# A change to a kernel

A Trainium2 kernel in raw Bass. Each change is traced through the code before it is run; then its result is given, and at the end why.

## The inputs

From the reference program:

~~~python
D_MODEL = 1024
BATCH = 1
SEQ = 256
DEPTH = 1
A_HEADS = 8
A_HEAD_DIM = 64
IDX_HEADS = 8
IDX_DIM = 32
TOPK_MAX = 256
Q_BLOCK = 128
REL_BUCKETS = 32
REL_MAX_DIST = 128
B_HEADS = 4
B_KEY_DIM = 128
B_VAL_DIM = 128
CHUNK = 64
N_EXPERTS = 32
TOP_K = 4
D_FF = 1024
SWIGLU_LIMIT = 7.0
SWIGLU_ALPHA = 1.702
EXPERT_BLOCK = 256
EPS = 1e-6
A_WIDTH = A_HEADS * A_HEAD_DIM
B_WIDTH = B_HEADS * B_VAL_DIM
IN_SPLITS = (A_WIDTH, A_WIDTH, A_WIDTH,
             IDX_HEADS * IDX_DIM, IDX_HEADS, IDX_DIM,
             B_HEADS * B_KEY_DIM, B_HEADS * B_KEY_DIM,
             B_WIDTH, B_WIDTH,
             D_MODEL, D_MODEL)
IN_WIDTH = sum(IN_SPLITS)
kernel_name = "hybrid_dsa_hgrn2_moe_block"
_drawn_inputs = setup_inputs
def setup_inputs(seed: int = 0) -> dict:
    key = jax.random.key(seed)
    ks = jax.random.split(key, 18)
    nrm = jax.random.normal
    f32 = jnp.float32
    return {
        "x": nrm(ks[0], (BATCH, SEQ, D_MODEL), f32),
        "w_in": nrm(ks[1], (DEPTH, D_MODEL, IN_WIDTH), f32) * D_MODEL ** -0.5,
        "w_up_a": nrm(ks[2], (DEPTH, A_WIDTH, D_MODEL), f32) * A_WIDTH ** -0.5,
        "w_up_b": nrm(ks[3], (DEPTH, B_WIDTH, D_MODEL), f32) * B_WIDTH ** -0.5,
        "w_out": nrm(ks[4], (DEPTH, D_MODEL, D_MODEL), f32) * D_MODEL ** -0.5,
        "norm_mix": 1.0 + 0.1 * nrm(ks[5], (DEPTH, D_MODEL), f32),
        "norm_ffn": 1.0 + 0.1 * nrm(ks[6], (DEPTH, D_MODEL), f32),
        "norm_final": 1.0 + 0.1 * nrm(ks[7], (D_MODEL,), f32),
        "hgrn_norm": 1.0 + 0.1 * nrm(ks[8], (DEPTH, B_HEADS, B_VAL_DIM), f32),
        "lb_logits": 0.5 * nrm(ks[9], (DEPTH + 1, B_HEADS * B_KEY_DIM), f32),
        "rel_bias": 0.5 * nrm(ks[10], (REL_BUCKETS, A_HEADS), f32),
        "w_router": nrm(ks[11], (DEPTH, D_MODEL, N_EXPERTS), f32) * D_MODEL ** -0.5,
        "b_router": 0.01 * nrm(ks[12], (DEPTH, N_EXPERTS), f32),
        "w_gu": nrm(ks[13], (DEPTH, N_EXPERTS, D_MODEL, 2 * D_FF), f32) * D_MODEL ** -0.5,
        "b_gu": 0.01 * nrm(ks[14], (DEPTH, N_EXPERTS, 2 * D_FF), f32),
        "w_down": nrm(ks[15], (DEPTH, N_EXPERTS, D_FF, D_MODEL), f32) * D_FF ** -0.5,
        "b_down": 0.01 * nrm(ks[16], (DEPTH, N_EXPERTS, D_MODEL), f32),
    }
def setup_inputs(seed=0):
    import zlib
    import numpy as np
    out = dict(_drawn_inputs(seed))
    spreads = {}
    factors = {'b_gu': 8.0, 'b_down': 8.0}
    for name, (base, spread) in spreads.items():
        noise = np.random.default_rng([zlib.crc32(name.encode()), seed]).standard_normal(out[name].shape)
        drawn = base * np.exp(spread * noise) if base else spread * noise
        out[name] = __import__('jax').numpy.asarray(drawn.astype(out[name].dtype))
    for name, factor in factors.items():
        out[name] = (out[name] * factor).astype(out[name].dtype)
    return out
~~~

## The kernel

This version passes the check below. Parts that the changes do not touch are left out, as marked.

~~~python
import math
from contextlib import ExitStack
import numpy as np
import concourse.bass as bass
from concourse import mybir
F32 = mybir.dt.float32
F32R = mybir.dt.float32r
I32 = mybir.dt.int32
U32 = mybir.dt.uint32
ALU = mybir.AluOpType
ACT = mybir.ActivationFunctionType
AX = mybir.AxisListType
P = 128
D, S = 1024, 256
NT = S // P
NJ = D // P
AH, AD = 8, 64
IH, ID = 8, 32
TOPK = min(256, S // 4)
BH, BD = 4, 128
NE, TOP_K, FF = 32, 4, 1024
BUCKETS, MAX_DIST = 32, 128
EPS = 1e-6
LIMIT, ALPHA = 7.0, 1.702
SLOTS = 64
# ... lines 26 to 32 left out
IN_COLS = {"iq": 1536, "aq": 0, "ak": 512, "av": 1024, "bq": 1832, "bf": 2344, "bi": 2856,
           "bg": 3368, "ga0": 3880, "ga1": 4392, "gb0": 4904, "gb1": 5416}
ORDER = ["iq", "aq", "ak", "av", "bq", "bf", "bi", "bg", "ga0", "ga1", "gb0", "gb1"]
# ... lines 36 to 38 left out
CHUNK = 4096
HALF = CHUNK // 2
N_PRE = len(ORDER) + 4
RAW = 3
SPLIT = 6
UP_A, UP_B, OUT0, OUT1 = range(len(ORDER), N_PRE)
# ... lines 45 to 70 left out
def shape_constants():
    i = np.arange(P)
    cols = np.full((P, 1), -0.5, np.float32)
    consts = np.concatenate([
        np.eye(P), i[:, None] < i[None, :], np.ones((P, P)),
        np.where(i[None, :] <= i[:, None], 0.0, NONCAUSAL),
        np.broadcast_to(np.arange(S + SLOTS), (P, S + SLOTS)), cols,
# ... lines 78 to 88 left out
def build(nc, x, w_in, w_up_a, w_up_b, w_out, norm_mix, norm_ffn, norm_final, hgrn_norm, lb_logits,
          rel_bias, w_router, b_router, w_gu, b_gu, w_down, b_down, consts, levels, onehot, out):
    ctx = ExitStack()
    with ctx:
        def sb(name, words, dt=F32, parts=P):
            return ctx.enter_context(nc.sbuf_tensor(name, [parts, words], dt))
        def sem(name):
            return ctx.enter_context(nc.semaphore(name))
# ... lines 97 to 122 left out
        qk_region, silu_g = qk_silu[:, 0:3072], qk_silu[:, 3072:CHUNK]
# ... lines 124 to 130 left out
        psum = ctx.enter_context(nc.psum_tensor("psum", [P, 8, 512], F32))
        rel_rows = nc.dram_tensor("rel_rows", (AH, SHIFTS, PITCH + 1), F32)
        def banks(a, b):
            return psum[:, a:b, :].rearrange("p b n -> p (b n)")
        ident, before, ones, noncausal = (cst[:, i * P:(i + 1) * P] for i in range(4))
# ... lines 136 to 151 left out
        crossT = qk_region[:, 1024:1536].rearrange("p (h t) -> p h t", h=BH)
# ... lines 153 to 158 left out
        hq, hk, hf, hprod = (hg[:, i * 1024:(i + 1) * 1024] for i in range(4))
        y_b_high, y_b_low = hg_r[:, 0:1024], hg_r[:, 1024:2048]
# ... lines 161 to 185 left out
        minus_half = take(1)
        lb0, lb1, lbm, lb, lb_rest = (take(BH) for _ in range(5))
        tiny_lb = tiny[:, at[0] - 5 * BH:at[0] - 3 * BH]
        g_hgrn = take(BH)
# ... lines 190 to 192 left out
        o_ss, o_rs = take(NT * BH), take(NT * BH)
# ... lines 194 to 233 left out
        y_a_low_ready, y_b_high_ready, y_b_low_ready = (
            sem("y_a_low_ready"), sem("y_b_high_ready"), sem("y_b_low_ready"))
        evacuated = [sem("evacuated0"), sem("evacuated1")]
        rel_done, rel_row_ready = sem("rel_done"), sem("rel_row_ready")
        sig_ready = sem("sig_ready")
        score_mm, relu_ready, masks_ready, bias_ready = (
            sem("score_mm"), sem("relu_ready"), sem("masks_ready"), sem("bias_ready"))
        logits_mm, logits_ready, max_ready, exp_ready, probs_ready = (
            sem("logits_mm"), sem("logits_ready"), sem("max_ready"), sem("exp_ready"), sem("probs_ready"))
        probsT_mm, probsT_ready, ya_mm, ya_ready = (
            sem("probsT_mm"), sem("probsT_ready"), sem("ya_mm"), sem("ya_ready"))
# ... lines 245 to 253 stand in the diff
        ffn_gain_in, gu_bias_in, down_bias_in, final_gain_in = (
            sem(n) for n in ("ffn_gain_in", "gu_bias_in", "down_bias_in", "final_gain_in"))
        h2T_ready, h2T_ready_act = sem("h2T_ready"), sem("h2T_ready_act")
        h2_ready, h2T_mm, router_mm, router_max, router_exp, sel_ready, pos_mm = (
            sem(n) for n in ("h2_ready", "h2T_mm", "router_mm", "router_max",
                             "router_exp", "sel_ready", "pos_mm"))
        table_ready, last_trip_ready = sem("table_ready"), sem("last_trip_ready")
        h2_ready_act, wr_ready, pick0_ready = sem("h2_ready_act"), sem("wr_ready"), sem("pick0_ready")
# ... lines 262 to 299 left out
        def _(sp):
            for r in range(NT):
                sp.dma_start(xr[:, r, :], x[0, r * P:(r + 1) * P, :]).then_inc(x_in[r], 16)
            for n in range(SPLIT):
                s = slot_of(n)
                if n == RAW:
                    sp.wait_ge(rel_row_ready, 1)
                    sp.dma_start(rel_rows.ap(), rel_row.unsqueeze(1).broadcast_to([AH, SHIFTS, PITCH + 1])).then_inc(
# ... lines 308 to 322 left out
                c0 = IN_COLS[ORDER[n]]
                w = IDX_W if n == 0 else 512
                sp.dma_start(slot_in(n), w_in_v[:, :, c0:c0 + w]).then_inc(w_loaded[s], 16)
            for n in range(SPLIT, OUT0):
                s = slot_of(n)
                for half in range(2):
# ... lines 329 to 332 left out
                    if n < len(ORDER):
                        c0, j0 = IN_COLS[ORDER[n]], 4 * half
# ... lines 335 to 342 left out
                        sp.wait_ge(w_used[RAW - 1], turn_of(SPLIT - 1))
                        sp.dma_start(slot4(slot_of(OUT0 + c)), out_v[:, 4 * c:4 * c + 4, :]).then_inc(
                            w_loaded[slot_of(OUT0 + c)], 16)
            def load_chunk(e, p, c):
                src = gu_v[bass.ds(e, 1), :, 2 * c:2 * c + 2, :].rearrange("e p j n -> (e p) j n")
                sp.dma_start(homes[GU_HOME[p][c]].rearrange("p (j n) -> p j n", j=2), src).then_inc(gu_loaded[p][c // 2], 16)
            def load_pair(e, p, n):
                src = gu_v[bass.ds(e, 1), :, 4 * n:4 * n + 4, :].rearrange("e p j n -> (e p) (j n)")
                sp.dma_start(gu_pair[p][n], src).then_inc(gu_loaded[p][n], 16)
# ... lines 352 to 358 stand in the diff
            load_chunk(0, 0, 3)
            sp.wait_ge(merge_mm, NJ // 2)
            load_chunk(0, 0, 1)
            load_down(1, 1, 0)
            sp.wait_ge(merged_low_ready, NJ // 2)
            load_chunk(1, 1, 0)
            sp.wait_ge(w_used[slot_of(OUT0)], turn_of(SPLIT - 1) + 1)
            load_chunk(0, 0, 2)
# ... lines 367 to 453 left out
        def _(pe):
            mm = nc.tensor.matmul
            def transposes(src, bank0, done):
                for r in range(NT):
# ... lines 458 to 460 left out
                    dst = banks(bank0 + 2 * r, bank0 + 2 * r + 2).rearrange("p (j t) -> p j t", j=NJ)
# ... lines 462 to 469 left out
            def half_T(n, half):
                (high, low), b = split_parts(n, IN_FORM), 2 * (n % 2) + half
                for c in range(2):
                    dst = psum[:, b, c * S:(c + 1) * S]
                    cols = slice((2 * half + c) * P, (2 * half + c + 1) * P)
# ... lines 475 to 482 left out
            def half_tok(n, half):
                (high, low), b = split_parts(n, IN_FORM), 2 * (n % 2) + half
                rows = slice(half * P, (half + 1) * P)
                for j in range(NJ):
                    mm(psum[:, b, :], hT_high[:, j, rows], high[:, j, :], start=(j == 0), stop=False)
                    mm(psum[:, b, :], hT_low[:, j, rows], high[:, j, :], start=False, stop=False)
                if half == 0:
                    low_part(n)
                for j in range(NJ):
                    last = mm(psum[:, b, :], hT_high[:, j, rows], low[:, j, :], start=False, stop=(j == NJ - 1))
                return last
            def rows_T(n, half, amid=None):
                high, low = split_parts(n, IN_FORM)
                rows = range(4 * half, 4 * half + 4)
                dst = [psum[:, 2 * (n % 2) + c // 2, (c % 2) * S:(c % 2 + 1) * S] for c in range(4)]
                for c in range(4):
                    cols = slice(c * P, (c + 1) * P)
                    for j in rows:
                        mm(dst[c], high[:, j, cols], hT_high[:, j, :], start=(j == 0 and c % 2 == 0), stop=False,
                           skip_group_check=True)
                        mm(dst[c], high[:, j, cols], hT_low[:, j, :], start=False, stop=False, skip_group_check=True)
                    if c == 0 and amid:
                        amid()
                low_part(n, half)
                for c in range(4):
                    cols = slice(c * P, (c + 1) * P)
                    for j in rows:
# ... lines 510 to 516 stand in the diff
                    toks, dst = slice(r * P, (r + 1) * P), psum[:, 2 * (n % 2) + r, :]
# ... lines 518 to 523 stand in the diff
                    for j in rows:
                        last = mm(dst, hT_high[:, j, toks], low[:, j, :], start=False, stop=(j == NJ - 1),
                                  skip_group_check=True)
                return last
            def project(n, half, amid=None):
                if half == 0 or n >= SPLIT:
                    pe.wait_ge(high_ready, parts_before(n) + half + 1)
                if half == 0 and n >= 2:
                    pe.wait_ge(evacuated[n % 2], n // 2)
                if n < SPLIT:
                    last = half_tok(n, half) if ORDER[n] == "av" else half_T(n, half)
# ... lines 535 to 541 stand in the diff
                mm(psum[:, 7, :], idx_region[:, 512:640], idx_region[:, 512:1024], start=True, stop=True)
            pe.wait_ge(ident_in, 16)
            transposes(lambda r: (xn_ready, r + 1), 0, xT_done)
            pe.wait_ge(rel_in, 32)
            mm(psum[0:AH, 7, 0:PITCH + 1], rel_sb, oh_dist, start=True, stop=True).then_inc(rel_done, 1)
            pe.wait_ge(hT_ready, NT)
            pe.wait_ge(w_loaded[slot_of(0)], 16)
            w0 = slot_in(0)
            for m in range(2):
# ... lines 551 to 560 left out
            def scores(r):
                keys = (r + 1) * P
                for m in range(2):
                    for g in range(4):
                        rows = slice(g * ID, (g + 1) * ID)
                        last = mm(psum[:, 4 + g, m * keys:(m + 1) * keys], iqT[rows, m, r * P:(r + 1) * P],
                                  ik4[rows, 0:keys], start=True, stop=True)
                last.then_inc(score_mm, 1)
            def logits(r):
                keys = (r + 1) * P
                for m in range(4):
                    for a in range(2):
                        rows = slice(a * AD, (a + 1) * AD)
                        dst = banks(4, 8)[:, (4 * a + m) * keys:(4 * a + m + 1) * keys]
                        last = mm(dst, qT[rows, m, r * P:(r + 1) * P], kT[rows, m, 0:keys], start=True, stop=True)
                last.then_inc(logits_mm, 1)
            def probs_T(rnd):
                dst = banks(4, 6).rearrange("p (g q) -> p g q", q=P)
# ... lines 579 to 583 left out
            def values():
                dst = banks(4, 6).rearrange("p (m q) -> p m q", m=4)
                for h in range(AH):
                    rows = slice((h % 2) * AD, (h % 2 + 1) * AD)
                    cols = slice(h * AD, (h + 1) * AD)
                    at = 4 * (h % 2) + h // 2
                    mm(dst[rows, h // 2, :], v_a[:, 0, cols], pT0[:, at, :], start=True, stop=False)
                    last = mm(dst[rows, h // 2, P:S], v_a[:, 1, cols], pT1[:, at, :], start=False, stop=True)
                last.then_inc(ya_mm, 1)
            def diagonal():
                pe.wait_ge(hgrn_ready, 1)
                dst = banks(6, 8).rearrange("p (g t) -> p g t", t=P)
                for g in range(BH * NT):
                    for n in range(4):
                        block, cols = slice(32 * n, 32 * n + 32), slice(g * P + 32 * n, g * P + 32 * n + 32)
                        last = mm(dst[block, g, block], hk[:, cols], hq[:, cols], start=True, stop=True)
                last.then_inc(diag_mm, 1)
            def level(l):
                pe.wait_ge(level_ready, l + 1)
                dst = psum[:, 6 + l % 2, :]
                if l == LEVELS - 2:
                    for g in range(BH * NT):
                        for n in range(2):
                            at = g * P + 64 * n
                            last = mm(dst[64 * n:64 * n + 32, g * 64 + 32 * n:g * 64 + 32 * n + 32], hk[:, at:at + 32],
                                      hq[:, at + 32:at + 64], start=True, stop=True)
                elif l < LEVELS - 2:
                    for g in range(BH * NT):
                        for n in range(4):
                            cols = slice(g * P + 32 * n, g * P + 32 * n + 32)
                            odd = hq[:, cols].rearrange("p (n a l) -> p a n l", a=2, l=1 << l)[:, 1]
                            last = mm(dst[32 * n:32 * n + 32, g * 64 + 16 * n:g * 64 + 16 * n + 16], hk[:, cols], odd,
                                      start=True, stop=True)
                elif l < LEVELS:
                    for g in range(BH * NT):
                        odd = hq[:, g * P:(g + 1) * P].rearrange("p (n a l) -> p a n l", a=2, l=1 << l)[:, 1]
                        keys = P if l < LEVELS - 1 else P // 2
                        last = mm(dst[0:keys, g * 64:(g + 1) * 64], hk[:, g * P:g * P + keys], odd, start=True, stop=True)
                else:
                    for h in range(BH):
                        last = mm(dst[:, h * P:(h + 1) * P], hk[:, h * S:h * S + P], hq[:, h * S + P:(h + 1) * S],
# ... lines 625 to 651 left out
            project(7, 0, amid=diagonal)
# ... lines 653 to 681 left out
            for h in range(BH):
                cols = slice(h * P, (h + 1) * P)
# ... lines 684 to 686 left out
            last.then_inc(o_mm, 1)
            project(11, 1)
            def up(n, m, y_high, y_low):
                high, low = split_parts(n, UP_FORM)
                dst = psum[:, m // 2, (m % 2) * S:(m % 2 + 1) * S]
                cols = slice(m * P, (m + 1) * P)
                tok = [slice(k * S, (k + 1) * S) for k in range(4)]
# ... lines 694 to 699 left out
            pe.wait_ge(o_normed, 1)
            ob = hq.rearrange("p (r h e) -> p r h e", r=NT, h=BH)
            dst = banks(6, 8).rearrange("p (h t) -> p h t", h=BH)
            for h in range(BH):
                for r in range(NT):
                    last = nc.tensor.transpose(dst[:, h, r * P:(r + 1) * P], ob[:, r, h, :], ident)
            last.then_inc(yb_mm, 1)
            pe.wait_ge(ya_ready, 1)
            pe.wait_ge(y_a_low_ready, 1)
            pe.wait_ge(high_ready, parts_before(UP_A) + 2)
            low_part(UP_A, 1)
            pe.wait_ge(evacuated[0], len(ORDER) // 2)
            for m in range(NJ):
                if m == NJ // 2:
                    pe.wait_ge(evacuated[1], len(ORDER) // 2)
                last = up(UP_A, m, y_a_high, y_a_low)
# ... lines 716 to 722 stand in the diff
            halves = [(r, half) for r in range(NT) for half in range(2)]
            def residual():
                pe.wait_ge(x_parts_ready, 3)
                for r, half in halves:
                    cols = slice(r * D + half * 512, r * D + (half + 1) * 512)
                    mm(psum[:, 4 + 2 * r + half, :], ident_r, x_high[:, cols], start=True, stop=False,
                       skip_group_check=True)
                    last = mm(psum[:, 4 + 2 * r + half, :], ident_r, x_low[:, cols], start=False, stop=True,
                              skip_group_check=True)
                last.then_inc(y_mm, 1)
            for m in range(NJ):
# ... lines 734 to 737 left out
                last = up(UP_B, m, y_b_high, y_b_low)
                if m % 2:
                    last.then_inc(merge_mm, 1)
            def h2_transposes(r):
                dst = banks(2 * r, 2 * r + 2).rearrange("p (j t) -> p j t", j=NJ)
# ... lines 743 to 761 left out
            def out_product(r, half, c):
                dst, toks, cols = psum[:, 4 + 2 * r + half, :], slice(r * P, (r + 1) * P), slice(half * 512, (half + 1) * 512)
# ... lines 764 to 792 left out
            for n in range(4):
                rows = slice(32 * n, 32 * n + 32)
                mm(psum[rows, 1, 0:3 * NE], before[:, rows], sel_pad, start=True, stop=False, skip_group_check=True)
            for n in range(4):
                rows = slice(32 * n, 32 * n + 32)
                mm(psum[rows, 1, NE:3 * NE], ones[:, rows], sel[:, 0, :].unsqueeze(1).broadcast_to([P, 2, NE]),
                   start=False, stop=False, skip_group_check=True)
            for n in range(4):
                rows = slice(32 * n, 32 * n + 32)
                last = mm(psum[rows, 1, 2 * NE:3 * NE], ones[:, rows], sel[:, 1, :], start=False, stop=True,
# ... lines 803 to 816 left out
            def combine(r, half):
                rows = slice(half * SLOTS, (half + 1) * SLOTS)
                return mm(psum[:, 4 + 2 * r + half, :], combT_sb[rows, r * P:(r + 1) * P], y_sb[rows, :],
# ... lines 820 to 839 left out
            def gate_up_bias(i):
                pe.wait_ge(comb_ready, i + 1)
                for b in range(2):
                    for half in range(2):
                        rows = slice((2 * b + half) * NE, (2 * b + half + 1) * NE)
                        mm(psum[half * 64:half * 64 + 64, b, :], which_expert[rows, :],
                           bias_gu[rows, :].rearrange("p (m h q) -> p h m q", h=2, q=4)[:, half],
# ... lines 847 to 953 left out
            for r, half in halves:
                rows = slice((2 * r + half) * NE, (2 * r + half + 1) * NE)
                mm(psum[:, 4 + 2 * r + half, :], gatesT_sb[rows, r * P:(r + 1) * P], bias_dn[rows, :],
# ... lines 957 to 961 left out
        def _(act):
# ... lines 963 to 966 left out
            f(row_max[0][:, 1:2], row_max[0][:, 0:1], ACT.Square)
# ... lines 968 to 970 left out
            for r in range(NT):
                act.wait_ge(x_in[r], 16)
                f(junk, xr[:, r, :], ACT.Square, accum_out=ss[:, r:r + 1]).then_inc(squares, 1)
                act.wait_ge(squares, r + 1)
            for dst, src in [
                (tiny_lb, lb_logits), (g_hgrn, hgrn_norm),
# ... lines 977 to 980 left out
            def take_high(n, half=0):
                s = slot_of(n)
                if n < SPLIT:
                    act.wait_ge(w_loaded[s], 16 * turn_of(n))
                    f(slot_r[high_slot(n)][:, :], ring[:, s, :], ACT.Copy).then_inc(high_ready, 1)
                else:
                    act.wait_ge(half_loaded[s][half], 16 * half_turn(n))
                    words = slice(half * HALF, (half + 1) * HALF)
                    f(slot_r[high_slot(n)][:, words], ring[:, s, words], ACT.Copy).then_inc(high_ready, 1)
            for r in range(NT):
                act.wait_ge(hT_ready, r + 1)
                cols = slice(r * P, (r + 1) * P)
                f(hT_high[:, :, cols], hT[:, :, cols], ACT.Copy).then_inc(hT_high_ready, 1)
# ... lines 994 to 1001 left out
            def proj(n):
                return banks(2 * (n % 2), 2 * (n % 2) + 2)
# ... lines 1004 to 1006 left out
            f(qk_region[:, 0:1024], proj(1), ACT.Copy).then_inc(evacuated[1], 1)
            act.wait_ge(score_mm, 1)
            f(work[:, :], banks(4, 8), ACT.Relu, scale=ID ** -0.5).then_inc(relu_ready, 1)
            take_high(4)
            chunk_done(2)
            f(kT, proj(2).rearrange("p (m t) -> p m t", m=4), ACT.Copy).then_inc(evacuated[0], 1)
            act.wait_ge(score_mm, 2)
            f(work0[:, :].rearrange("p (g k) -> p g k", g=4), psum[:, 4:8, 0:2 * P], ACT.Relu,
              scale=ID ** -0.5).then_inc(relu_ready, 1)
            take_high(5)
            chunk_done(3)
            f(va_region[:, :], proj(3), ACT.Copy).then_inc(evacuated[1], 1)
# ... lines 1019 to 1021 left out
            f(hq, proj(4), ACT.Sigmoid).then_inc(sig_ready, 1)
# ... lines 1023 to 1025 left out
            f(hf, proj(5), ACT.Sigmoid).then_inc(evacuated[1], 1)
# ... lines 1027 to 1034 left out
            f(vb_region, proj(6), ACT.Copy).then_inc(evacuated[0], 1)
            take_high(8, 1)
            def copy_probsT(rnd):
                act.wait_ge(probsT_mm, rnd + 1)
                src = banks(4, 6).rearrange("p (h s q) -> p h s q", h=4, s=2)
                f(pT0[:, 4 * rnd:4 * rnd + 4, P:S], src[:, :, 0, :], ACT.Copy)
                f(pT1[:, 4 * rnd:4 * rnd + 4, :], src[:, :, 1, :], ACT.Copy).then_inc(probsT_ready, 1)
            chunk_done(7)
            f(silu_g, proj(7), ACT.Sigmoid).then_inc(sig_ready, 1)
# ... lines 1044 to 1052 left out
            f(pT0[:, :, 0:P], banks(4, 6).rearrange("p (h q) -> p h q", h=AH), ACT.Copy).then_inc(probsT_ready, 1)
# ... lines 1054 to 1056 left out
            f(y_a_high, banks(4, 6), ACT.Copy).then_inc(ya_ready, 1)
            for g in range(4):
                act.dma_start(bias_gu[g * NE:(g + 1) * NE, :], b_gu[0][:, (g // 2) * FF:(g // 2 + 1) * FF]).then_inc(
                    gu_bias_in, 16)
            act.dma_start(g_ffn, norm_ffn[0].rearrange("(p j) -> p j", j=NJ)).then_inc(ffn_gain_in, 16)
            chunk_done(9)
            f(sig_a[:, 1024:2048], proj(9), ACT.Sigmoid).then_inc(evacuated[1], 1)
            take_high(11, 0)
            take_high(11, 1)
            chunk_done(10)
            f(sig_b[:, 0:1024], proj(10), ACT.Sigmoid).then_inc(evacuated[0], 1)
            take_high(12, 0)
            take_high(12, 1)
            act.wait_ge(o_mm, 1)
            f(hk, banks(6, 8), ACT.Square).then_inc(o_squared, 1)
            act.dma_start(wr_sb, w_router[0].rearrange("(p j) e -> p (j e)", j=NJ)).then_inc(router_w_in, 16)
# ... lines 1073 to 1080 stand in the diff
                f(out_high_words[c][:, words], ring[:, slot_of(OUT0 + c), words], ACT.Copy).then_inc(high_ready, 1)
            act.wait_ge(w_loaded[slot_of(OUT0)], 16 * (turn_of(SPLIT - 1) + 1))
            out_w_to_high(0, 0)
            out_w_to_high(0, 1)
            f(ident_r, ident, ACT.Copy).then_inc(x_parts_ready, 1)
            act.wait_ge(x_back, 32)
            f(x_high, work[:, :], ACT.Copy).then_inc(x_parts_ready, 1)
            for b in range(NJ // 2):
                act.wait_ge(merge_ready, b + 1)
                f(merged_high[:, 2 * b:2 * b + 2, :], sig_a[:, b * 512:(b + 1) * 512].rearrange("p (m t) -> p m t", m=2),
                  ACT.Copy).then_inc(merged_high_ready, 1)
# ... lines 1092 to 1095 left out
            def copy_h2T(r):
                act.wait_ge(h2T_mm, 2 * r + 2)
                f(h2T[:, 4:8, r * P:(r + 1) * P], psum[:, 2 * r + 1, :].rearrange("p (j t) -> p j t", j=4),
                  ACT.Copy).then_inc(h2T_ready_act, 1)
            for n in range(2 * NT):
# ... lines 1101 to 1103 left out
                if n % 2 == 0:
                    f(h2[:, n // 2, :, 0:64], psum[:, 4 + n, :].rearrange("p (q j) -> p j q", j=NJ),
                      ACT.Copy).then_inc(h2_ready_act, 1)
# ... lines 1107 to 1110 left out
                f(work0[:, 512:1024], psum[:, 4 + n, :], ACT.Square, scale=D ** -0.5,
# ... lines 1112 to 1114 left out
            f(xg_sb, psum[:, 3, :], ACT.Copy).then_inc(xg_rows_ready, 1)
# ... lines 1116 to 1122 left out
            def item(i, last=False):
                act.wait_ge(gate_ready, i + 1)
                f(sig_sb, gate_sb, ACT.Sigmoid, scale=ALPHA).then_inc(sigm_ready, 1)
                act.wait_ge(actT_mm, i + 1)
                f(actT_sb, psum[:, 2, :], ACT.Copy).then_inc(actT_ready, 1)
                act.wait_ge(combT_mm, i + 1)
                f(combT_sb, psum[:, 0, 0:NT * P], ACT.Copy).then_inc(combT_ready, 1)
                if not last:
                    act.wait_ge(xg_mm, i + 2)
                    f(xg_sb, psum[:, 3, :], ACT.Copy).then_inc(xg_rows_ready, 1)
                act.wait_ge(y_mm, i + 2)
                f(y_sb, psum[:, 2, :], ACT.Copy).then_inc(y_ready, 1)
# ... lines 1135 to 1139 left out
            for n in range(2 * NT):
                act.wait_ge(all_mm, n + 1)
                f(hg[:, n * 512:(n + 1) * 512], psum[:, 4 + n, :], ACT.Square, scale=D ** -0.5,
                  accum_out=ms[:, n:n + 1]).then_inc(final_ss, 1)
            for r in range(NT):
                act.wait_ge(gained, 2 * (r + 1))
                act.wait_ge(final_rs, r + 1)
                f(out_sb[:, r, 512:D], out_sb[:, r, 512:D], ACT.Copy, scale=rs[:, r:r + 1]).then_inc(out_ready_act, 1)
# ... lines 1148 to 1150 left out
        def _(dve):
            v = nc.vector
            steps = [0]
            def link(ins):
                steps[0] += 1
                ins.then_inc(dve_step, 1)
                dve.wait_ge(dve_step, steps[0])
            def bc(ap, shape):
                return ap.broadcast_to(shape)
# ... lines 1160 to 1164 left out
            for r in range(NT):
                dve.wait_ge(xT_done, r + 1)
                v.tensor_tensor(hT[:, :, r * P:(r + 1) * P], banks(2 * r, 2 * r + 2).rearrange("p (j t) -> p j t", j=NJ),
                                bc(g_mix.unsqueeze(2), [P, NJ, P]), ALU.mult).then_inc(hT_ready, 1)
# ... lines 1169 to 1171 left out
            link(v.tensor_tensor(lbm, lb0, lb1, ALU.max))
            v.tensor_tensor(lb0, lb0, lbm, ALU.subtract)
            v.tensor_tensor(lb1, lb1, lbm, ALU.subtract).then_inc(lb_shifted, 1)
            for r in range(NT):
                dve.wait_ge(hT_high_ready, r + 1)
                cols = slice(r * P, (r + 1) * P)
                v.tensor_tensor(hT_low[:, :, cols], hT[:, :, cols], hT_high[:, :, cols].bitcast(F32),
                                ALU.subtract).then_inc(hT_low_ready, 1)
            def take_low(n, half=0):
                dve.wait_ge(high_ready, parts_before(n) + half + 1)
                words = slice(0, CHUNK) if n < SPLIT else slice(half * HALF, (half + 1) * HALF)
                v.tensor_tensor(slot_r[slot_of(n)][:, words], ring[:, slot_of(n), words],
                                slot_r[high_slot(n)][:, words].bitcast(F32), ALU.subtract).then_inc(low_ready, 1)
            take_low(1)
            dve.wait_ge(lb_exp, 1)
            link(v.tensor_tensor(lbm, lb0, lb1, ALU.add))
            link(v.reciprocal(lbm, lbm))
            link(v.tensor_tensor(lb, lb0, lbm, ALU.mult))
            v.tensor_scalar(lb_rest, lb, -1.0, 1.0, ALU.mult, ALU.add)
            def proj(n):
                return banks(2 * (n % 2), 2 * (n % 2) + 2)
# ... lines 1193 to 1197 left out
            def top_keys(n, r, sc, relu, between=None):
                dve.wait_ge(relu_ready, n)
                link(v.tensor_scalar(sc, relu[:, 0, :], w_idx[:, r, 0:1], None, ALU.mult))
                for at in range(1, IH):
                    h = 4 * (at % 2) + at // 2
                    link(v.scalar_tensor_tensor(sc, relu[:, at, :], w_idx[:, r, h:h + 1], sc, ALU.mult, ALU.add))
                own = sc[:, r * P:(r + 1) * P]
                link(v.tensor_tensor(own, own, noncausal, ALU.add))
                for k in range(TOPK // 8):
                    if k == 5 and between:
                        take_low(between)
                    link(v.max(top8, sc))
                    link(v.match_replace(sc, top8, sc, TAKEN))
                link(v.tensor_scalar(sc, sc, TAKEN, DROPPED, ALU.not_equal, ALU.mult))
                v.tensor_tensor(own, own, noncausal, ALU.add).then_inc(masks_ready, 1)
# ... lines 1213 to 1223 left out
            v.scalar_tensor_tensor(hq, proj(4), BD ** -0.5, hq, ALU.mult, ALU.mult).then_inc(evacuated[0], 1)
            take_low(6, 0)
            take_low(6, 1)
            def biased_logits(n, r, bias):
# ... lines 1228 to 1230 left out
                v.scalar_tensor_tensor(probs[r], banks(4, 8)[:, 0:AH * keys].rearrange("p (h s) -> p h s", h=AH),
                                       AD ** -0.5, bias, ALU.mult, ALU.add).then_inc(logits_ready, 1)
            def row_maxima(n, r):
                dve.wait_ge(logits_ready, n + 1)
                link(v.tensor_reduce(row_max[r], probs[r], AX.X, ALU.max))
# ... lines 1236 to 1240 left out
            for h in range(BH):
                fh = hf[:, h * S:(h + 1) * S]
                last = v.tensor_scalar(fh, fh, lb_rest[:, h:h + 1], lb[:, h:h + 1], ALU.mult, ALU.add)
            link(last)
            v.tensor_scalar(hk, hf, -1.0, 1.0, ALU.mult, ALU.add).then_inc(hgrn_ready, 1)
# ... lines 1246 to 1250 left out
            link(v.tensor_tensor(mixT, banks(6, 8).rearrange("p (g t) -> p g t", t=P),
                                 bc(ident.unsqueeze(1), [P, BH * NT, P]), ALU.mult))
            v.tensor_tensor(hq, hq, hf, ALU.mult).then_inc(level_ready, 1)
# ... lines 1254 to 1256 left out
            products = hf
            def next_level(l, products):
                dve.wait_ge(level_mm, l + 1)
                size = 1 << l
                if l == LEVELS:
                    v.tensor_copy(crossT, psum[:, 6 + l % 2, :].rearrange("p (h t) -> p h t", h=BH)).then_inc(mix_ready, 1)
# ... lines 1263 to 1265 left out
                data = psum[:, 6 + l % 2, :].rearrange("p (g n l) -> p g n l", g=BH * NT, l=size)
                n = 64 // size
                if l == LEVELS - 2:
                    for k in range(2):
                        keys = slice(64 * k, 64 * k + 32)
                        v.copy_predicated(odd[keys, :, k], bc(mask.unsqueeze(1), [P, BH * NT, n, size])[keys, :, k],
                                          data[keys, :, k])
                else:
                    keys = P if l < LEVELS - 1 else P // 2
                    v.copy_predicated(odd[0:keys], bc(mask.unsqueeze(1), [P, BH * NT, n, size])[0:keys], data[0:keys])
                pairs = products.rearrange("p (n a) -> p n a", a=2)
                nb = 512 // size
                q2 = hq.rearrange("p (n a l) -> p n a l", a=2, l=size)
                k2 = hk.rearrange("p (n a l) -> p n a l", a=2, l=size)
                grown = hprod[:, offset[0]:offset[0] + nb]
                offset[0] += nb
                v.tensor_tensor(q2[:, :, 1, :], q2[:, :, 1, :], bc(pairs[:, :, 0:1], [P, nb, size]), ALU.mult)
                v.tensor_tensor(grown, pairs[:, :, 0], pairs[:, :, 1], ALU.mult)
                v.tensor_tensor(k2[:, :, 0, :], k2[:, :, 0, :], bc(pairs[:, :, 1:2], [P, nb, size]),
# ... lines 1285 to 1287 left out
            def normalise(n, r):
                keys = (r + 1) * P
                dve.wait_ge(exp_ready, n)
                link(v.reciprocal(den[r], den[r]))
                v.tensor_tensor(probs[r], probs[r], bc(den[r].unsqueeze(2), [P, AH, keys]),
# ... lines 1293 to 1298 left out
            v.tensor_tensor(silu_g, proj(7), silu_g, ALU.mult).then_inc(evacuated[1], 1)
# ... lines 1300 to 1304 left out
            take_low(10, 0)
            products = next_level(4, products)
            take_low(10, 1)
            products = next_level(5, products)
            dve.wait_ge(ya_ready, 1)
            v.tensor_tensor(y_a_low, banks(4, 6), y_a_high.bitcast(F32), ALU.subtract).then_inc(y_a_low_ready, 1)
            take_low(11, 0)
            products = next_level(6, products)
            take_low(11, 1)
# ... lines 1314 to 1334 stand in the diff
                v.tensor_tensor(out_low_words[c][:, words], ring[:, slot_of(OUT0 + c), words],
                                out_high_words[c][:, words].bitcast(F32), ALU.subtract).then_inc(low_ready, 1)
            for n in range(2):
                dve.wait_ge(evacuated[n], len(ORDER) // 2)
            for b in range(NJ // 2):
                cols = slice(b * 512, (b + 1) * 512)
                if b < NJ // 2 - 1:
                    dve.wait_ge(up_a_mm, b + 1)
                else:
# ... lines 1344 to 1350 left out
            def merged_to_low(b):
                m = slice(2 * b, 2 * b + 2)
# ... lines 1353 to 1355 left out
                v.tensor_tensor(merged_low[:, m, :], sig_a[:, b * 512:(b + 1) * 512].rearrange("p (m t) -> p m t", m=2),
                                merged_high[:, m, :].bitcast(F32), ALU.subtract).then_inc(merged_low_ready, 1)
            dve.wait_ge(up_a_ready, NJ // 2)
            for b in range(NJ // 2):
                cols = slice(b * 512, (b + 1) * 512)
                dve.wait_ge(merge_mm, b + 1)
                link(v.tensor_tensor(merge_b, psum[:, b, :], sig_b[:, cols], ALU.mult))
                v.tensor_tensor(sig_a[:, cols], merge_b, sig_a[:, cols], ALU.add).then_inc(merge_ready, 1)
# ... lines 1364 to 1372 left out
            v.tensor_tensor(wr3, wr3, bc(g_ffn.unsqueeze(2), [P, NJ, NE]), ALU.mult).then_inc(wr_ready, 1)
            def route(r):
                dve.wait_ge(router_mm, r + 1)
                dve.wait_ge(rs_ready, NT + r + 1)
                link(v.scalar_tensor_tensor(r_logits[:, r, :], psum[:, 2 * r, 0:NE], rs[:, r:r + 1], router_b,
                                            ALU.mult, ALU.add))
                link(v.max(r_top[:, r, :], r_logits[:, r, :]))
                link(v.max_index(itiny[:, r * 8:(r + 1) * 8], r_top[:, r, :], r_logits[:, r, :]))
                link(v.tensor_tensor(choice[:, r], bc(iota[:, 0:NE].unsqueeze(1), [P, TOP_K, NE]),
                                     bc(itiny[:, r * 8:r * 8 + TOP_K].unsqueeze(2), [P, TOP_K, NE]), ALU.is_equal))
                v.tensor_reduce(sel[:, r, :], choice[:, r].rearrange("p k e -> p e k"), AX.X, ALU.add).then_inc(sel_ready, 1)
# ... lines 1384 to 1387 left out
            def rows_out(r):
                dve.wait_ge(out_mm, 2 * r + 2)
                stream = psum[:, 5 + 2 * r, :].rearrange("p (q j) -> p j q", j=NJ)
                for tiles in (slice(0, 4), slice(4, 8)):
# ... lines 1392 to 1403 left out
            link(v.tensor_scalar(pos, sel, -1.0e4, 1.0e4, ALU.mult, ALU.add))
            dve.wait_ge(pos_mm, 1)
            link(v.tensor_tensor(pos, pos, psum[:, 1, 0:NT * NE].rearrange("p (r e) -> p r e", r=NT), ALU.add))
# ... lines 1407 to 1412 left out
            link(v.tensor_scalar(n_over, counts, float(SLOTS), None, ALU.is_gt))
            for c in range(2, S // SLOTS):
                link(v.scalar_tensor_tensor(n_over, counts, float(c * SLOTS), n_over, ALU.is_gt, ALU.add))
            link(v.tensor_tensor_scan(cum, n_over, sel_pad[:, NT * NE:], 0.0, ALU.add, ALU.add))
            link(v.tensor_scalar(odd_steps, iota[0:1, 0:S * TOP_K // SLOTS:2], cum[0:1, NE - 1:NE], None, ALU.is_lt))
            link(v.tensor_reduce(half_over, odd_steps, AX.X, ALU.add))
            v.tensor_scalar(table[0:1, 2 * TAB:2 * TAB + 1], half_over, float(NE // 2 - 1), None,
                            ALU.add).then_inc(last_trip_ready, 1)
            link(v.tensor_scalar(table[0:1, 2 * TAB + 1:2 * TAB + 2], half_over, 2.0, float(NE - 3), ALU.mult, ALU.add))
            g_rows = g_ffn.rearrange("p (h c) -> p c h", h=2)
            def rows_to_columns(n):
                dve.wait_ge(gather_mm, n)
                v.tensor_tensor(xgT_sb.rearrange("p (c h s) -> p c h s", c=4, h=2),
                                psum[:, 3, :].rearrange("p (c h s) -> p c h s", c=4, h=2),
                                bc(g_rows.unsqueeze(3), [P, 4, 2, SLOTS]), ALU.mult).then_inc(xg_ready, 1)
            rows_to_columns(1)
            dve.wait_ge(router_exp, 1)
            link(v.reciprocal(r_den, r_den))
            link(v.tensor_tensor(r_gate, r_gate, bc(r_den.unsqueeze(2), [P, NT, TOP_K]), ALU.mult))
            for r in range(NT):
                last = v.tensor_tensor(choice_g[:, r], choice[:, r], bc(r_gate[:, r, :].unsqueeze(2), [P, TOP_K, NE]),
                                       ALU.mult)
            link(last)
            for r in range(NT):
                last = v.tensor_reduce(gates[:, r, :], choice_g[:, r].rearrange("p k e -> p e k"), AX.X, ALU.add)
            link(last)
            v.tensor_copy(gates4, bc(gates.unsqueeze(2), [P, NT, 4, NE])).then_inc(gates_ready, 1)
# ... lines 1440 to 1449 left out
            def combine_one_hots(i, first=False):
                e, s0 = (i, 0) if first else item_of(i)
                dve.wait_ge(y_mm, i + 1)
                for r in range(NT):
                    v.tensor_scalar(comb[:, r, :].rearrange("p (a s) -> p a s", a=2),
                                    bc(iota[:, bass.ds(s0, SLOTS)].unsqueeze(1), [P, 2, SLOTS]),
                                    pos[:, r, bass.ds(e, 1)], gates[:, r, bass.ds(e, 1)], ALU.is_equal, ALU.mult)
                v.tensor_copy(which_expert, bc(expert_ident[:, bass.ds(e, 1)], [P, SLOTS])).then_inc(comb_ready, 1)
            def item(t, p, first=False, last_one=False):
# ... lines 1459 to 1465 left out
                if last_one or (first and p == 0):
# ... lines 1467 to 1471 left out
                    v.scalar_tensor_tensor(act_sb.rearrange("p (q m) -> p m q", q=4),
                                           lin_sb.rearrange("p (m q) -> p m q", q=4), 1.0,
                                           sig_sb.rearrange("p (m q) -> p m q", q=4), ALU.add,
# ... lines 1475 to 1484 left out
                v.scalar_tensor_tensor(lin_sb, lin_sb, 1.0, gate_sb, ALU.add, ALU.mult).then_inc(moe_dve, 1)
# ... lines 1486 to 1492 left out
            cum_row = bc(cum[0:1, :].unsqueeze(1), [1, over, NE])
            link(v.tensor_tensor(over_le, cum_row, bc(iota[0:1, 0:over].unsqueeze(2), [1, over, NE]), ALU.is_le))
            link(v.tensor_reduce(over_e, over_le, AX.X, ALU.add))
            link(v.tensor_tensor(over_le, over_le, cum_row, ALU.mult))
            link(v.tensor_reduce(over_before, over_le, AX.X, ALU.max))
            link(v.tensor_tensor(over_before, iota[0:1, 0:over], over_before, ALU.subtract))
            link(v.tensor_scalar(over_before, over_before, 1.0, float(S // SLOTS - 1), ALU.add, ALU.min))
            link(v.tensor_scalar(over_none, over_e, float(NE), float(S // SLOTS), ALU.is_equal, ALU.mult))
            link(v.tensor_tensor(over_before, over_before, over_none, ALU.max))
# ... lines 1502 to 1514 left out
            for n in range(2 * NT):
                dve.wait_ge(final_ss, n + 1)
                cols = slice((n % 2) * 512, (n % 2 + 1) * 512)
# ... lines 1518 to 1525 left out
        def _(pool):
            g = nc.gpsimd
            steps = [0]
            def root(dst, src, width, n, done):
                g.tensor_scalar(src, src, 1.0 / width, EPS, ALU.mult, ALU.add).then_inc(pool_step, 1)
                steps[0] += 1
                pool.wait_ge(pool_step, steps[0])
                g.tensor_tensor(dst, src, minus_half.broadcast_to([P, n]), ALU.pow).then_inc(done, 1)
            g.memset(row_max[0][:, 0:1], 0.0)
            g.memset(idx_region[:, 512:1024], 0.0).then_inc(cell_zero, 1)
            g.memset(minus_half, -0.5).then_inc(half_set, 1)
            pool.wait_ge(half_set, 1)
            for r in range(NT):
                pool.wait_ge(squares, r + 1)
                root(rs[:, r:r + 1], ss[:, r:r + 1], D, 1, rs_ready)
            pool.wait_ge(bias_in, 16 * 2 * P // SHIFTS)
            for n, (sc, bias, keys) in enumerate(((score1, bias1, S), (score0, bias0, P))):
                pool.wait_ge(masks_ready, n + 1)
                g.tensor_tensor(bias, bias, sc.unsqueeze(1).broadcast_to([P, AH, keys]), ALU.add).then_inc(bias_ready, 1)
            pool.wait_ge(o_squares, 1)
            root(o_rs, o_ss, BD, NT * BH, o_rs_ready)
            pool.wait_ge(x_parts_ready, 2)
            g.tensor_tensor(x_low, work[:, :], x_high.bitcast(F32), ALU.subtract).then_inc(x_parts_ready, 1)
            pool.wait_ge(y_mm, 1)
            g.memset(combT_sb, 0.0).then_inc(combT_ready, 1)
            pool.wait_ge(out_mm, 2 * NT)
            g.memset(y_sb, 0.0).then_inc(y_ready, 1)
            def mean_root(r, done):
                g.tensor_scalar(ms[:, 2 * r:2 * r + 1], ms[:, 2 * r:2 * r + 1], ms[:, 2 * r + 1:2 * r + 2], EPS,
                                ALU.add, ALU.add).then_inc(pool_step, 1)
                steps[0] += 1
                pool.wait_ge(pool_step, steps[0])
                g.tensor_tensor(rs[:, r:r + 1], ms[:, 2 * r:2 * r + 1], minus_half, ALU.pow).then_inc(done, 1)
# ... lines 1559 to 1566 left out
def kernel(**inputs):
# ... lines 1568 to 1571 left out
    arrays["in_lb_logits"] = np.ascontiguousarray(
        inputs["lb_logits"].reshape(2, BH, P).transpose(2, 0, 1).reshape(P, 2 * BH))
# ... lines 1574 to 1583 left out
~~~

## The check

Each version is built for the chip and then run in the instruction-level simulator with its race detector on. The run must end, and the outputs must be finite and agree with the reference within bounds. A version can fail by a data race, a semaphore race, a deadlock, NaN or inf, wrong values, a read of memory that it has not written, or a refusal by the build. The simulator fills memory that was never written with NaN and refuses most reads of bytes that still belong to an earlier tile. The race detector takes semaphore waits and drains, with what follows from them, as order. Queue order serves between TensorE's matmuls and transposes, except in the row-tile case below; on another engine it does not order a compute instruction's write after an earlier compute instruction's read, whatever the distance. It also counts as data races, when nothing orders them, two engines on one PSUM bank and 32-partition quadrant, reads included; two matmuls from different row tiles of one tiling mode into one bank and quadrant; and two Pool instructions in which different Q7 cores both read or both write the same 16 partitions, the cores being counted from each operand's start partition. A wait on an engine's compute instruction covers its earlier compute instructions. Most reads of SBUF or PSUM bytes last written under another tensor's name are refused, padding included.

## Change 1, to the kernel above

~~~diff
--- before.py
+++ after.py
@@ -245,9 +245,8 @@
         lb_shifted, lb_exp, dve_step = sem("lb_shifted"), sem("lb_exp"), sem("dve_step")
         hgrn_ready, diag_mm, level_ready, level_mm, mix_ready = (
             sem("hgrn_ready"), sem("diag_mm"), sem("level_ready"), sem("level_mm"), sem("mix_ready"))
-        o_mm, o_squared, o_squares, o_rs_ready, o_normed, yb_mm, yb_ready = (
-            sem(n) for n in ("o_mm", "o_squared", "o_squares", "o_rs_ready", "o_normed",
-                             "yb_mm", "yb_ready"))
+        o_mm, o_gated, o_squared, o_squares, o_rs_ready, o_normed, yb_mm = (
+            sem(n) for n in ("o_mm", "o_gated", "o_squared", "o_squares", "o_rs_ready", "o_normed", "yb_mm"))
         up_a_mm, up_a_ready = sem("up_a_mm"), sem("up_a_ready")
         merge_mm, merge_ready, out_mm = sem("merge_mm"), sem("merge_ready"), sem("out_mm")
         merged_high_ready, merged_low_ready = sem("merged_high_ready"), sem("merged_low_ready")
@@ -352,7 +351,7 @@
             def load_down(e, p, c):
                 src = down_v[bass.ds(e, 1), :, 4 * c:4 * c + 4, :].rearrange("e p m n -> (e p) m n")
                 sp.dma_start(slot4(DOWN_HOME[p][c]), src).then_inc(down1_loaded if c else down0_loaded[p], 16)
-            sp.wait_ge(yb_ready, 1)
+            sp.wait_ge(o_gated, 1)
             load_down(0, 0, 1)
             sp.wait_ge(half_used[slot_of(UP_A)][1], half_turn(UP_A))
             load_chunk(0, 0, 0)
@@ -510,7 +509,7 @@
                         last = mm(dst[c], low[:, j, cols], hT_high[:, j, :], start=False, stop=(j == NJ - 1),
                                   skip_group_check=True)
                 return last
-            def rows_tok(n, half):
+            def rows_tok(n, half, amid=None):
                 high, low = split_parts(n, IN_FORM)
                 rows = range(4 * half, 4 * half + 4)
                 for r in range(NT):
@@ -518,6 +517,8 @@
                     for j in rows:
                         mm(dst, hT_high[:, j, toks], high[:, j, :], start=(j == 0), stop=False, skip_group_check=True)
                         mm(dst, hT_low[:, j, toks], high[:, j, :], start=False, stop=False, skip_group_check=True)
+                    if r == 0 and amid:
+                        amid()
                 low_part(n, half)
                 for r in range(NT):
                     toks, dst = slice(r * P, (r + 1) * P), psum[:, 2 * (n % 2) + r, :]
@@ -535,7 +536,8 @@
                     if half:
                         last.then_inc(w_used[slot_of(n)], 1)
                 else:
-                    last = rows_tok(n, half) if ORDER[n] == "bi" else rows_T(n, half, amid)
+                    rows = rows_tok if ORDER[n] in ("bi", "bg") else rows_T
+                    last = rows(n, half, amid)
                     last.then_inc(half_used[slot_of(n)][half], 1)
             pe.wait_ge(cell_zero, 1)
             for _ in range(4):
@@ -716,7 +718,6 @@
                 if m % 2 and m < NJ - 1:
                     last.then_inc(up_a_mm, 1)
             last.then_inc(half_used[slot_of(UP_A)][1], 1)
-            pe.wait_ge(y_b_high_ready, 1)
             pe.wait_ge(y_b_low_ready, 1)
             pe.wait_ge(high_ready, parts_before(UP_B) + 2)
             low_part(UP_B, 1)
@@ -1073,8 +1074,10 @@
             take_high(13, 0)
             chunk_done(11)
             f(sig_b[:, 1024:2048], proj(11), ACT.Sigmoid).then_inc(evacuated[1], 1)
-            act.wait_ge(yb_ready, 1)
-            f(y_b_high, hf, ACT.Copy).then_inc(y_b_high_ready, 1)
+            act.wait_ge(yb_mm, 1)
+            for h in range(BH):
+                cols = slice(h * S, (h + 1) * S)
+                f(y_b_high[:, cols], banks(6, 8)[:, cols], ACT.Copy, scale=g_hgrn[:, h:h + 1]).then_inc(y_b_high_ready, 1)
             take_high(13, 1)
             def out_w_to_high(c, part):
                 words = slice(part * HALF, (part + 1) * HALF)
@@ -1314,21 +1317,21 @@
             next_level(7, products)
             take_low(12, 0)
             take_low(12, 1)
+            dve.wait_ge(o_mm, 1)
+            v.tensor_tensor(hq, banks(6, 8), silu_g, ALU.mult).then_inc(o_gated, 1)
             dve.wait_ge(o_squared, 1)
             v.tensor_reduce(o_ss, hk.rearrange("p (g e) -> p g e", e=BD), AX.X, ALU.add).then_inc(o_squares, 1)
+            dve.wait_ge(o_gated, 1)
             dve.wait_ge(o_rs_ready, 1)
             o3 = hq.rearrange("p (g e) -> p g e", e=BD)
-            v.tensor_tensor(o3, banks(6, 8).rearrange("p (g e) -> p g e", e=BD),
-                            bc(o_rs.unsqueeze(2), [P, NT * BH, BD]), ALU.mult).then_inc(o_normed, 1)
+            v.tensor_tensor(o3, o3, bc(o_rs.unsqueeze(2), [P, NT * BH, BD]), ALU.mult).then_inc(o_normed, 1)
             take_low(13, 0)
-            dve.wait_ge(yb_mm, 1)
             for h in range(BH):
                 cols = slice(h * S, (h + 1) * S)
-                last = v.scalar_tensor_tensor(hf[:, cols], banks(6, 8)[:, cols], g_hgrn[:, h:h + 1], silu_g[:, cols],
-                                              ALU.mult, ALU.mult)
-            last.then_inc(yb_ready, 1)
-            dve.wait_ge(y_b_high_ready, 1)
-            v.tensor_tensor(y_b_low, hf, y_b_high.bitcast(F32), ALU.subtract).then_inc(y_b_low_ready, 1)
+                dve.wait_ge(y_b_high_ready, h + 1)
+                last = v.scalar_tensor_tensor(y_b_low[:, cols], banks(6, 8)[:, cols], g_hgrn[:, h:h + 1],
+                                              y_b_high[:, cols].bitcast(F32), ALU.mult, ALU.subtract)
+            last.then_inc(y_b_low_ready, 1)
             def out_w_to_low(c, part):
                 words = slice(part * HALF, (part + 1) * HALF)
                 dve.wait_ge(high_ready, parts_before(OUT0 + c) + part + 1)
~~~

### Trace

**1. The hunks.**
- H1: semaphore `yb_ready` is replaced by `o_gated`; the count is unchanged.
- H2: SP's wait before `load_down(0, 0, 1)` moves from `yb_ready` to `o_gated`.
- H3, H4: `rows_tok` takes `amid` and calls it after the high matmuls of `r == 0`.
- H5: chunk "bg" (n = 7) goes through `rows_tok`; PSUM banks 2 and 3, token-major.
- H6: PE drops `wait_ge(y_b_high_ready, 1)`.
- H7: ACT waits on `yb_mm` and writes `y_b_high` in four Copies from `banks(6, 8)` with `scale=g_hgrn[:, h:h + 1]`; `y_b_high_ready` now counts to 4.
- H8: DVE gains `hq = banks(6, 8) * silu_g` after `o_mm`; the normalising multiply works in place on `hq`; `y_b_low` is written per head from `banks(6, 8)` after `y_b_high_ready >= h + 1`.

**2. H3 to H5, layout of chunk 7.** `ORDER[7]` is "bg" and 7 ≥ `SPLIT` = 6, so the `else` arm of `project` runs. `2 * (n % 2) + r` gives bank 2 for r = 0 and bank 3 for r = 1, each 512 columns wide. `proj(7)` is `banks(2, 4)`, so `silu_g` now holds (r, h, e) with tokens on partitions. `ob = hq.rearrange("p (r h e) -> p r h e", ...)` gives the same order for the output held in banks 6 and 7, so the new product pairs matching elements. The element count is 1024 on all three operands.

**3. Do the accumulation flags survive `amid`?** Half 0 runs j = 0..3. `start=(j == 0)` fires once in bank 2 (r = 0) and once in bank 3 (r = 1); half 1 runs j = 4..7 without a start. `project(7, 0, amid=diagonal)` puts `diagonal` between the two r groups, and it writes `banks(6, 8)` only. Its starts clear bits in banks 6 and 7, and the groups in banks 2 and 3 keep theirs. `project(6, ...)` passes `amid=None` unless hidden calls say otherwise, and `if r == 0 and amid` skips it.

**4. H8, the new read after `o_mm`: who else reads banks 6 and 7 then?** PE ends the output matmuls with `last.then_inc(o_mm, 1)`. The two consumers are now:
- ACT: `act.wait_ge(o_mm, 1)`, then `f(hk, banks(6, 8), ACT.Square).then_inc(o_squared, 1)`.
- DVE: `dve.wait_ge(o_mm, 1)`, then `v.tensor_tensor(hq, banks(6, 8), silu_g, ALU.mult).then_inc(o_gated, 1)`.

Both read both banks on all 128 partitions, so all four quadrants coincide. Before the change DVE first touched these banks after `dve.wait_ge(o_squared, 1)`. Now that wait stands one line after the read.

**5. Is ACT's Square ordered before DVE's read by another path?** DVE's latest waits ahead of the read are `take_low(12, 0)`, `take_low(12, 1)` and `o_mm`. `take_low(12, 1)` waits on `high_ready >= parts_before(12) + 2`, raised by ACT's `take_high(12, 1)`. On ACT that Copy comes directly before `act.wait_ge(o_mm, 1)` and the Square. The wait covers ACT's earlier instructions only, so it stops short of the Square. `o_mm` comes from PE and cannot follow the Square, since the Square waits on it. Hunk H8 prints every DVE line between `next_level(7, products)` and the read, and none waits on a later ACT increment.

**6. Is DVE's read ordered before the Square?** ACT would need a wait on `o_gated` or on a later DVE increment. The ACT lines from `chunk_done(10)` to the Square are printed: `take_high(12, 0)` and `take_high(12, 1)` wait on `half_loaded`, then `o_mm`. `o_gated` is waited on by SP and by DVE itself. Nothing raised after the new read can feed `o_mm`, because the read waits on `o_mm`. The two reads are released by the same increment and have no order in either direction. The Trainium skill, page "PSUM — Partial Sum Buffer", states that a ScalarE read and a VectorE read of one bank and quadrant collide, whether or not the columns overlap. The check counts this pair as a data race. It holds on every schedule.

**7. The write of `hq` in the same instruction.** Earlier PE reads of `hq` in `level(...)` precede the instruction that raises `o_mm`, which DVE waits on. The in-place `o3 * o_rs` follows `dve.wait_ge(o_gated, 1)`, which closes the same-engine read after write. One input lies in PSUM, one in SBUF, which is legal for VectorE.

**8. PE's transposes into banks 6 and 7.** They wait on `o_normed`. DVE raises it after its own PSUM read, and after `o_squared`, so both readers are finished. Closed by `pe.wait_ge(o_normed, 1)`.

**9. H7 and H8, the per-head loop.** With S = 256, head h covers columns 256h to 256h + 255 of `banks(6, 8)`: h = 0, 1 in bank 6 and h = 2, 3 in bank 7.
- DVE h = 0 waits `y_b_high_ready >= 1` and reads bank 6; ACT's h = 1 Copy also reads bank 6 and waits on nothing from DVE.
- DVE h = 1 waits for 2; both ACT reads of bank 6 are done, and ACT is in bank 7.
- DVE h = 2 waits for 3 and reads bank 7 beside ACT's h = 3 Copy.
- DVE h = 3 waits for 4; clear.

Trips h = 0 and h = 2 are a second and third unordered pair of the same kind, reached after the pair of step 6.

**10. Removed waits.** `dve.wait_ge(yb_mm, 1)` is gone, but `y_b_high_ready >= 1` follows `act.wait_ge(yb_mm, 1)`, so the transposes precede DVE's reads. PE's dropped wait is covered: `y_b_low_ready` is raised by the h = 3 instruction, after `y_b_high_ready >= 4`. If `hg_r` views `hg`, `y_b_high` lies over `hq`, last read by the transposes behind `yb_mm`, and `y_b_low` lies over `hk`, whose reduce is followed through `o_squares` and `o_rs_ready`. The definition of `hg_r` is left out.

**11. H2.** `o_gated` follows the last printed read of `silu_g` and `o_mm`. What `slot4(DOWN_HOME[0][1])` overlays is defined in lines left out, so the earlier start of that load is not judged.

**12. Liveness and operands.** `o_gated` depends on `o_mm` and `take_low(12, 1)`. SP's loads up to `OUT0` are issued before its wait on `o_gated`. ACT's `take_high(13, 0)` precedes its `yb_mm` wait, so DVE's `take_low(13, 0)` passes; `take_high(13, 1)` follows the Copies, which need only `yb_mm`. No cycle appears. A Copy with a pointer scale has the form `func(scale * in + bias)`, and each `scalar_tensor_tensor` has a single PSUM input. Each changed semaphore has a single incrementing engine.

**13. Weighing.** The printed lines give no ground for a refusal by the build, a deadlock or a layout error. The first fault met should be step 6: ACT's Square and DVE's new product both read banks 6 and 7 on `o_mm` alone, unordered on every schedule. The head-loop pairs of step 9 come later and are of the same class. The forecast is a data race, reported as a PSUM bank conflict between ScalarE and VectorE.

Verdict before the run: it fails with a data race (chance of passing: 2 in 100).

### Result

The version failed with a data race.

~~~text
PsumBankConflict: PSUM bank conflict (core 0): Activation READ(psum) and the earlier DVE READ(psum) both use PSUM bank 6, partitions 0-31, and nothing orders them: the earlier instruction is DVE instruction #143 and engine Activation is only synchronized with DVE instructions through #140.
Prior Instruction I-3449 : DVE TensorTensor wait:S[o_mm]>=1 out=[dt.float32@hg_set:[[4096, 128], [1, 1024]]] in=[dt.float32@psum_set+3072:[[4096, 128], [1, 1024]], dt.float32@qk_silu_set+3072:[[4096, 128], [1, 1024]]] op=AluOpType.mult  update:S[o_gated]++1
Current Instruction I-3033 : ACT Activation wait:S[o_mm]>=1 out=[dt.float32@hg_set+1024:[[4096, 128], [1, 1024]]] in=[dt.float32@psum_set+3072:[[4096, 128], [1, 1024]], 0, 1, 0] func=ActivationFunctionType.Square  update:S[o_squared]++1
~~~

## Trying a fix

Step 6 found it: I-3449, DVE's product, and I-3033, ACT's Square, both wait only on o_mm and read PSUM bank 6, partitions 0-31; ACT knows DVE through #140, not #143. Step 9 names the same slip at h = 0 and h = 2, mended too.

~~~diff
--- before.py
+++ after.py
@@ -1318,7 +1318,6 @@
             take_low(12, 0)
             take_low(12, 1)
-            dve.wait_ge(o_mm, 1)
+            dve.wait_ge(o_squared, 1)
             v.tensor_tensor(hq, banks(6, 8), silu_g, ALU.mult).then_inc(o_gated, 1)
-            dve.wait_ge(o_squared, 1)
             v.tensor_reduce(o_ss, hk.rearrange("p (g e) -> p g e", e=BD), AX.X, ALU.add).then_inc(o_squares, 1)
             dve.wait_ge(o_gated, 1)
@@ -1329,5 +1328,5 @@
             for h in range(BH):
                 cols = slice(h * S, (h + 1) * S)
-                dve.wait_ge(y_b_high_ready, h + 1)
+                dve.wait_ge(y_b_high_ready, 2 * (h // 2) + 2)
                 last = v.scalar_tensor_tensor(y_b_low[:, cols], banks(6, 8)[:, cols], g_hgrn[:, h:h + 1],
                                               y_b_high[:, cols].bitcast(F32), ALU.mult, ALU.subtract)
~~~

The product now follows o_squared, which itself follows o_mm. In the head loop DVE waits for counts 2, 2, 4, 4, so ACT has left bank 6, then bank 7, before DVE reads it; four increments suffice, and ACT waits for nothing from this loop. Two left-out places could hide a second fault: the home of load_down(0, 0, 1), now released by o_gated, and the order of the g_hgrn load before ACT's Copies. Both are likely sound. Chance of passing: 82 in 100.

The patched version passed the check.

The pass confirms both waits together; neither was tested alone, and the patched version was not run on a chip. The patch cures the fault: the reads are really ordered. It gives up the overlap of Square and product, and SP's `load_down(0, 0, 1)` now also waits behind the Square. ACT waiting on `o_gated` before the Square, with DVE's product back on `o_mm`, would be another order for the first pair; it was not run. The forecast's "likely sound" guessed at left-out lines.

## Why change 1 failed

Two engines may not be on one PSUM bank and quadrant unordered, reads included: the check says so, and the Trainium skill, page "PSUM — Partial Sum Buffer", states for trn2 status 1004 and mostly wrong data for the readers, so a run on a chip could give wrong values wherever the reads overlap (not run). Before the change, `dve.wait_ge(o_squared, 1)` stood ahead of DVE's first read after the output matmuls.

The trace in hindsight. The forecast was right; steps 4 to 6 decide the case, and they hold. Step 4's "first touched" is true only when counted from `o_mm`, since DVE reads banks 6 and 7 earlier for `mixT` and in `next_level`. The failing run did not reach the head-loop pairs of step 9, and the patched version orders them too, so no run shows them failing. Step 10 rested on the left-out definition of `hg_r`, and step 11 left `slot4(DOWN_HOME[0][1])` unjudged. The patched version passed with `hg_r` as it was and with SP still waiting on `o_gated`, but that count now comes after the Square, so the release at the earlier moment stays untested.

To carry over. When a change moves an access to PSUM earlier, list every access of another engine to the same bank and quadrant that may still be pending, such as those released by the same semaphore, and check that waits order each pair, in either direction and directly or through other engines, since two reads also collide. In a loop where one engine follows another through column slices, check that each of the other engine's slices in that bank and quadrant is either covered by the wait count or itself ordered after the follower's access.
